# A change to a kernel

A Trainium2 kernel in raw Bass. Each change is traced through the code before it is run; then its result is given, and at the end why.

## The inputs

From the reference program:

~~~python
D_MODEL = 1024
BATCH = 1
SEQ = 128
DEPTH = 1
DEC_BATCH = 1
DEC_SEQ = 512
PAST_LEN = 128
GRID_W = 64
N_HEADS = 8
N_KV_HEADS = 2
GROUP = N_HEADS // N_KV_HEADS
HEAD_DIM = 64
ATTN_WIDTH = N_HEADS * HEAD_DIM
KV_WIDTH = N_KV_HEADS * HEAD_DIM
WINDOW = 128
BLOCK = 128
ROPE_THETA = 10000.0
AXIS_DIM = HEAD_DIM // 2
AXIS_FREQS = AXIS_DIM // 2
CONV_CH = D_MODEL - ATTN_WIDTH
CONV_K = 31
CONV_PAD = CONV_K // 2
IN_WIDTH = ATTN_WIDTH + 2 * KV_WIDTH + 2 * CONV_CH
MIX_WIDTH = ATTN_WIDTH + CONV_CH
N_KEYS = 128
N_EXPERTS = N_KEYS * N_KEYS
PEER_HEADS = 8
PEER_QDIM = 256
PEER_HALF = PEER_QDIM // 2
PEER_TOPK = 16
PEER_TOKEN_BLOCK = 128
EPS = 1e-6
kernel_name = "hybrid_dit_swa_conformer_peer_step"
_drawn_inputs = setup_inputs
def setup_inputs(seed: int = 0) -> dict:
    key = jax.random.key(seed)
    ks = jax.random.split(key, 24)
    f = jnp.float32
    n = lambda k, shape, s: jax.random.normal(k, shape, f) * s
    return {
        "x_prompt": n(ks[0], (BATCH, SEQ, D_MODEL), 1.0),
        "x_sample": n(ks[1], (DEC_BATCH, DEC_SEQ, D_MODEL), 1.0),
        "cache_k": n(ks[2], (DEC_BATCH, DEPTH, PAST_LEN, N_KV_HEADS, HEAD_DIM), 1.0),
        "cache_v": n(ks[3], (DEC_BATCH, DEPTH, PAST_LEN, N_KV_HEADS, HEAD_DIM), 1.0),
        "c": n(ks[4], (DEC_BATCH, D_MODEL), 1.0),
        "c_ctx": n(ks[5], (D_MODEL,), 1.0),
        "norm1": 1.0 + n(ks[6], (DEPTH, D_MODEL), 0.01),
        "norm2": 1.0 + n(ks[7], (DEPTH, D_MODEL), 0.01),
        "w_ada": n(ks[8], (DEPTH, D_MODEL, 6 * D_MODEL), 0.5 * D_MODEL ** -0.5),
        "b_ada": n(ks[9], (DEPTH, 6 * D_MODEL), 0.02),
        "w_in": n(ks[10], (DEPTH, D_MODEL, IN_WIDTH), D_MODEL ** -0.5),
        "w_out": n(ks[11], (DEPTH, MIX_WIDTH, D_MODEL), MIX_WIDTH ** -0.5),
        "q_norm": 1.0 + n(ks[12], (DEPTH, HEAD_DIM), 0.01),
        "k_norm": 1.0 + n(ks[13], (DEPTH, HEAD_DIM), 0.01),
        "attn_sink": n(ks[14], (DEPTH, N_HEADS), 0.5),
        "conv_dw": n(ks[15], (DEPTH, CONV_K, CONV_CH), CONV_K ** -0.5),
        "conv_dw_b": n(ks[16], (DEPTH, CONV_CH), 0.02),
        "conv_ln_g": 1.0 + n(ks[17], (DEPTH, CONV_CH), 0.01),
        "conv_ln_b": n(ks[18], (DEPTH, CONV_CH), 0.02),
        "conv_pw": n(ks[19], (DEPTH, CONV_CH, CONV_CH), CONV_CH ** -0.5),
        "peer_wq": n(ks[20], (DEPTH, D_MODEL, PEER_HEADS * PEER_QDIM), D_MODEL ** -0.5),
        "peer_keys": n(ks[21], (DEPTH, PEER_HEADS, 2, N_KEYS, PEER_HALF), PEER_HALF ** -0.5),
        "peer_u": n(ks[22], (DEPTH, N_EXPERTS, D_MODEL), D_MODEL ** -0.5),
        "peer_v": n(ks[23], (DEPTH, N_EXPERTS, D_MODEL), 1.0),
    }
def setup_inputs(seed=0):
    import zlib
    import numpy as np
    out = dict(_drawn_inputs(seed))
    spreads = {}
    factors = {'cache_k': 3.197,
     'cache_v': 11.356,
     'norm1': 5.718,
     'norm2': 11.131,
     'q_norm': 8.0,
     'k_norm': 5.518,
     'attn_sink': 8.0,
     'conv_dw_b': 4.348,
     'conv_ln_g': 36.58,
     'conv_ln_b': 17.754}
    for name, (base, spread) in spreads.items():
        noise = np.random.default_rng([zlib.crc32(name.encode()), seed]).standard_normal(out[name].shape)
        drawn = base * np.exp(spread * noise) if base else spread * noise
        out[name] = __import__('jax').numpy.asarray(drawn.astype(out[name].dtype))
    for name, factor in factors.items():
        out[name] = (out[name] * factor).astype(out[name].dtype)
    return out
~~~

## The kernel

This version passes the check below. Parts that the changes do not touch are left out, as marked.

~~~python
from contextlib import ExitStack
import concourse.bass as bass
from concourse import mybir
F32 = mybir.dt.float32
F32R = mybir.dt.float32r
BF16 = mybir.dt.bfloat16
U32 = mybir.dt.uint32
ACT = mybir.ActivationFunctionType
ALU = mybir.AluOpType
AX_X = mybir.AxisListType.X
P = 128
D = 1024
# ... lines 13 to 15 left out
TILES = N // P
TP = TILES - 1
ORDER = (4, 3, 2, 1, 0)
N_GATHER = 2
N_DENSE = TILES - N_GATHER
ND = N_DENSE * P
HEADS, KV, HD = 8, 2, 64
# ... lines 23 to 32 left out
KEYS = 128
# ... lines 34 to 45 left out
    at = [starts[i] + j for i0, n, w0, w1 in ID_RUNS for i in range(i0, i0 + n) for j in range(w0, w1)]
# ... lines 47 to 52 left out
ADA_G = 4
# ... lines 54 to 79 left out
C_ID, C_SEL, C_ROT, C_MASK, C_IOTA, C_SUM, C_COS, C_SIN, C_AT = 0, 128, 130, 258, 898, 1026, 1028, 1540, 2052
C_END = C_AT + CAND
# ... lines 82 to 88 left out
GR = 4
GB = 16
JB = 8
STEPS = KEYS // JB
TG = 32
NG = ND // TG
QUAD = 4
GELU_AT = 84
# ... lines 97 to 103 stand in the diff
    for t, pair in ((TP, 0), (0, 0), (TP, 1), (0, 1), *((t, pair) for t in range(1, T_L // P) for pair in range(QC // 2))):
        if t == TP:
            spans, m0 = [(0, True, TP, 1)], 2
        elif t == 0:
            spans, m0 = [(0, True, 0, 2), (2, False, 0, 1)], 2
        elif t == T_L // P - 1:
            spans, m0 = [(0, False, 0, 1), (1, True, t - 1, 2)], 0
        else:
# ... lines 112 to 118 left out
def build(nc, x_in, wblk, vecs, consts, kctx, vctx, keys, table, ublk, vtab, y_out, o_k, o_v):
    ctx = ExitStack()
    with ctx:
        def sb(name, shape, dt=F32):
            return ctx.enter_context(nc.sbuf_tensor(name, shape, dt))
        def sem(name):
            return ctx.enter_context(nc.semaphore(name))
        x = sb("x", [P, DC, N])
        vec = sb("vec", [P, V_END])
        con = sb("con", [P, C_END])
        ones = sb("ones", [P, P])
        mod = sb("mod", [P, 48, 2])
        gain = sb("gain", [P, 2, 2, DC])
        qshift = sb("qshift", [P, 2, 2])
        scond = sb("scond", [P, DC, COLS])
        idxu = sb("idxu", [P, TILES, SLOTS], U32)
        gw = sb("gw", [P, TILES, SLOTS])
        ef = sb("ef", [P, TILES, SLOTS])
        h2tok = sb("h2tok", [P, N_GATHER, D])
        bestf = sb("bestf", [P, TILES, 2, TOP])
        top = sb("top", [P, TILES, TOP])
        topi = sb("topi", [P, TILES, TOP], U32)
        topf = sb("topf", [P, TILES, TOP], BF16)
        den = sb("den", [P, TILES * PH])
        rr = sb("rr", [P, QK, KV * TILES])
        mx, nm, sd, rs, es, rd = (sb(n, [P, 3, 4]) for n in ("mx", "nm", "sd", "rs", "es", "rd"))
        warm = sb("warm", [P, 1])
        ixr = sb("ixr", [P, 2, 8], U32)
        av, ge, cf = (sb(n, [P, GB]) for n in ("av", "ge", "cf"))
# ... lines 148 to 154 stand in the diff
            for k in shape:
                n *= k
            flat = slab[:, c0:c0 + n]
            names = "abcd"[:len(shape)]
            if len(shape) == 1:
                return flat
            return flat.rearrange(f"p ({' '.join(names)}) -> p {' '.join(names)}", **dict(zip(names, shape)))
        h = view(0, DC, N)
# ... lines 163 to 189 left out
        hit_early, hit_late = view(13824, TILES, N_EARLY, EARLY), view(14624, TILES, CAND, EARLY)
        place_early, place_late = (view(c0, TILES * EARLY * n // 2).bitcast(BF16).rearrange("p (t n k) -> p t n k", t=TILES, n=n)
                                   for c0, n in ((22784, N_EARLY), (23184, CAND)))
        half_early, half_late = view(22784, TILES, EARLY, N_EARLY // 2), view(23184, TILES, EARLY, CAND // 2)
        cand, cand2, eid = view(17824, TILES, CAND), view(18080, TILES, CAND), view(35456, TILES, CAND)
        last_early, last_late = view(35712, N_GATHER, N_EARLY, EARLY), view(36032, N_GATHER, CAND, EARLY)
        half_last_early, half_last_late = view(37312, N_GATHER, EARLY, N_EARLY // 2), view(37472, N_GATHER, EARLY, CAND // 2)
        ex = view(18608, TILES, PH, TOP)
# ... lines 198 to 204 stand in the diff
        gbuf = view(19456, 2, KEYS, TG)
        uraw, vraw = view(5120, 2, 2, DC, P), view(19456, 2, 2, D)
        rows = view(11264, GR, 2 * D)
        gin = view(33792, 2, NG, QUAD * TG)
        wgt = view(36864, 4, ND)
        scaled_out = view(33792, 4 * N_DENSE, P)
        slab_at = nc.lookup_mloc(slab).addr
        def split(name, c0, shape):
            return nc.alloc_sbuf_tensor_at(name, shape, F32R, offset=slab_at + 4 * c0)
        whi, uhi, vhi = split("whi", 0, [P, 2, ND]), split("uhi", 768, [P, 2, DC, P]), split("vhi", 3072, [P, 2, D])
        ulo, vlo, wlo = split("ulo", 5120, [P, 4, DC, P]), split("vlo", 19456, [P, 4, D]), split("wlo", 36864, [P, 4, ND])
# ... lines 216 to 218 left out
        hhi, hlo = split("hhi", 27648, [P, DC, ND]), split("hlo", 30720, [P, DC, ND])
        g_dram = nc.dram_tensor("g_dram", [KEYS // QUAD, P, NG, QUAD * TG], F32).ap()
        psum = ctx.enter_context(nc.psum_tensor("psum", [P, 8, 512], F32))
        def bank(b, n=1):
            return psum[:, b:b + n, :].rearrange("p a n -> p (a n)")
        ld_vec = sem("ld_vec"); ld_x = sem("ld_x"); ld_con = sem("ld_con"); ld_sel = sem("ld_sel"); ld_key = sem("ld_key"); cond_zero = sem("cond_zero"); ones_set = sem("ones_set"); cond_set = sem("cond_set")
        mod_set = sem("mod_set"); row_copied = sem("row_copied"); ada_tp = sem("ada_tp"); blk_done = sem("blk_done")
        squares = sem("squares"); sums = sem("sums"); sums_read = sem("sums_read"); inverse = sem("inverse"); root = sem("root"); piled = sem("piled"); x_squared = sem("x_squared")
        scaled = sem("scaled"); h_ready = sem("h_ready"); lin_act = sem("lin_act"); lin_dve = sem("lin_dve"); spread = sem("spread")
        znorm = sem("znorm"); rd_set = sem("rd_set"); root_summed = sem("root_summed"); root_inverse = sem("root_inverse"); rooted = sem("rooted"); rot_done = sem("rot_done"); rot_read = sem("rot_read"); qk_ready = sem("qk_ready"); sc_done = sem("sc_done")
        sc_read = sem("sc_read"); mx_ready = sem("mx_ready"); ex_done = sem("ex_done"); p_ready = sem("p_ready"); tp_done = sem("tp_done")
        tp_read = sem("tp_read"); pv_done = sem("pv_done"); attn_ready = sem("attn_ready"); conv_step = sem("conv_step")
        centred = sem("centred"); yscaled = sem("yscaled"); y_ready = sem("y_ready"); sk_done = sem("sk_done"); sk_read = sem("sk_read")
        slot_summed = sem("slot_summed"); less_set = sem("less_set"); exped = sem("exped"); picked = sem("picked"); found = sem("found"); looked = sem("looked")
# ... lines 233 to 239 stand in the diff
        ix_copied = sem("ix_copied"); dots = sem("dots"); gelued = sem("gelued"); coef = sem("coef");
        summed = sem("summed"); evacuated = sem("evacuated"); fin_tp = sem("fin_tp"); fin_read = sem("fin_read"); fin_scaled = sem("fin_scaled"); fin_added = sem("fin_added"); stored = sem("stored")
        kv_stored = sem("kv_stored")
        lead_in = [sem(f"lead_in{i}") for i in range(N_LEAD)]
        ring_in = [sem(f"ring_in{i}") for i in range(RING)]
        u_in, v_in, g_in, g_out = ([sem(f"{n}{i}") for i in range(2)] for n in ("u_in", "v_in", "g_in", "g_out"))
        row_in = [sem(f"row_in{i}") for i in range(GR)]
        block = ctx.enter_context(nc.Block())
        def V(col, n=1):
            return vec[:, col:col + n]
        ident = con[:, C_ID:C_ID + P]
# ... lines 251 to 254 left out
        def first_token(n):
            return g_group(n * BATCH // TG) * TG + n * BATCH % TG
        def by_vector(n):
            return BATCH // 2 if n in FETCH_IN else 0
        def final_bank(k, half):
            own = [2 + 2 * ORDER[N_GATHER + n] for n in range(N_DENSE)]
            return {(0, 0): 0, (0, 1): 1, (2, 1): own[0], (1, 0): own[0] + 1, (1, 1): own[1], (2, 0): 0,
                    (3, 1): own[1] + 1, (3, 0): 1, (4, 1): own[0], (4, 0): own[0] + 1}[k, half]
# ... lines 263 to 268 left out
        def _(sp):
# ... lines 270 to 284 left out
            sp.dma_start(con[:, 0:C_ROT], consts[:, 0:C_ROT]).then_inc(ld_sel, 16)
# ... lines 286 to 290 left out
            for dst, src in ((con[:, C_ROT:], consts[:, C_ROT:]), (kc, kctx), (vc, vctx)):
# ... lines 292 to 295 left out
            vv = vtab.rearrange("(i j two) n -> j i (two n)", i=KEYS, two=2)
# ... lines 297 to 323 left out
            quads = KEYS // QUAD
# ... lines 325 to 329 left out
            sp.wait_ge(dense_looked, 2 * N_DENSE)
# ... lines 331 to 342 left out
            sp.wait_ge(g_laid, ND // 4)
# ... lines 344 to 357 left out
            for n in range(N_DENSE - 1):
# ... lines 359 to 361 left out
            sp.wait_ge(fin_added, 4 * N_DENSE)
            store(TILES - 1, slice(4, DC))
            sp.wait_ge(fin_read, DC * N_GATHER + 4 * N_DENSE)
# ... lines 365 to 367 left out
        def _(pe):
# ... lines 369 to 382 left out
            def ada_turn(rows_, b, g):
                for j in range(ADA_G):
                    col = 2 * (ADA_G * g + j)
# ... lines 386 to 458 left out
            def rotate(c, turns):
# ... lines 460 to 463 left out
                pe.matmul(psum[:, 6, :], con[:, C_ROT:C_ROT + P], z[:, c, 0:T_L], start=True, stop=True).then_inc(rot_done, 1)
# ... lines 465 to 510 left out
            def score(un):
# ... lines 512 to 514 left out
                for cc in range(2):
# ... lines 516 to 518 left out
                    for at, own, t0, m in spans:
                        for g in range(KV):
                            part = slice(HD * g, HD * g + HD)
# ... lines 522 to 536 left out
            def values(un):
# ... lines 538 to 542 left out
                for at, own, t0, m in spans:
                    for j in range(m):
                        for g in range(KV):
                            v = vtok[:, t0 + j, HD * g:HD * g + HD] if own else vc[:, HD * g:HD * g + HD]
                            last = pe.matmul(psum[HD * g:HD * g + HD, 1 + 2 * (un % 2), 0:2 * P], v,
# ... lines 548 to 551 left out
            def conv_sum(src, b, chunks):
                for c in range(chunks):
                    pe.matmul(psum[:, b, :], ones[:], src[:, c, 0:512], start=(c == 0), stop=(c == chunks - 1))
                    last = pe.matmul(psum[:, b + 1, 0:NY - 512], ones[:], src[:, c, 512:NY], start=(c == 0), stop=(c == chunks - 1))
# ... lines 556 to 586 left out
            def out_block(j):
# ... lines 588 to 591 left out
                for c in range(DC):
                    if not j and c == DC - 1:
                        pe.wait_ge(mix_lo, DC)
                    for k, (w, m) in enumerate(((ohi[:, j % 2], mhi), (ohi[:, j % 2], mlo), (olo[:, j % 2], mhi))):
                        for part in range(2):
                            last = pe.matmul(lin[j % 2][:, 512 * part:512 * part + half_cols], w[:, c, :], m[:, c, half_cols * part:half_cols * (part + 1)],
# ... lines 598 to 619 left out
            def key_scores(b, i=None):
# ... lines 621 to 628 left out
                for k, t in enumerate(ORDER):
                    b0 = 4 + 2 * (b % 2) + k // 4
                    last = pe.matmul(psum[:, b0, (k % 4) * P:(k % 4 + 1) * P], q[:, at, t * P:(t + 1) * P], kt, start=True, stop=True)
# ... lines 632 to 643 left out
            def tile_turn(k):
                t = ORDER[k]
                for half in range(2):
                    for c in range(4):
                        last = pe.transpose(psum[:, 2 + half, c * P:(c + 1) * P], h[:, 4 * half + c, t * P:(t + 1) * P], ident)
# ... lines 649 to 659 left out
            for k in range(N_DENSE):
                pe.wait_ge(picked, 1)
                pe.wait_ge(dense_looked, 2 * (k + 1))
                pe.wait_ge(slot_summed, 1 + N_SUMMED * (PH - 1))
                pe.transpose(psum[:, SLOT_BANK[k], 0:P], ef[:, N_GATHER + k, :], ident)
                pe.transpose(psum[:, SLOT_BANK[k], P:2 * P], gw[:, N_GATHER + k, :], ident).then_inc(by_slot, 1)
            pe.wait_ge(mod_set, GROUPS1 + 1 + N_MID)
            pe.wait_ge(h2_tok, 2 * N_GATHER)
# ... lines 668 to 676 stand in the diff
                        pe.wait_ge(hot_d_set, FETCH_IN.index(at) + 1)
                if b >= 4:
                    pe.wait_ge(g_laid, b - 3)
                for m in range(4):
                    last = pe.matmul(psum[:, 4 + b % 4, m * P:(m + 1) * P], hot_a[:, at % 2, 4 * half + m, :], hot_b[:, at % 2, 4 * half + m, :], start=True, stop=True)
                last.then_inc(g_made, 1)
                if b == ND // 8:
                    pe.wait_ge(slot_set, N_DENSE)
                    pe.wait_ge(hsplit, 2)
                    pe.wait_ge(ulo_set, 2)
                if b >= ND // 8:
                    n, c, k = early[b - ND // 8]
                    w, m = ((uhi[:, n], hhi), (uhi[:, n], hlo), (ulo[:, n], hhi))[k]
                    last = pe.matmul(psum[:, n, 0:ND], w[:, c, :], m[:, c, :], start=(c == 0 and k == 0), stop=(c == DC - 1 and k == 2))
                    if c == DC - 1 and k == 2:
                        last.then_inc(act_done, 1)
            def activations(n, jj):
# ... lines 694 to 698 left out
                for c in range(DC):
                    for w, m in ((uhi[:, b], hhi), (uhi[:, b], hlo), (ulo[:, jj % 4], hhi)):
                        last = pe.matmul(psum[:, b, 0:ND], w[:, c, :], m[:, c, :], start=(m_ == 0), stop=(m_ == 3 * DC - 1))
                        m_ += 1
                last.then_inc(act_done, 1)
            def outputs(n, jj, start, stop):
# ... lines 705 to 707 left out
                for t in range(N_DENSE):
                    part = slice(t * P, (t + 1) * P)
                    for half in range(2):
                        cols = slice(512 * half, 512 * (half + 1))
                        for k, (w, m) in enumerate(((whi[:, b], vhi[:, b]), (whi[:, b], vlo[:, r]), (wlo[:, r], vhi[:, b]))):
                            last = pe.matmul(psum[:, 2 + 2 * t + half, :], w[:, part], m[:, cols], start=start and k == 0, stop=stop and k == 2)
                last.then_inc(out_done, 1)
            def first_outputs(t):
                part = slice(t * P, (t + 1) * P)
                for half in range(2):
                    cols = slice(512 * half, 512 * (half + 1))
                    for k, (w, m) in enumerate(((whi[:, 0], vhi[:, 0]), (whi[:, 0], vlo0), (wlo[:, 0], vhi[:, 0]))):
                        last = pe.matmul(psum[:, 2 + 2 * t + half, :], w[:, part], m[:, cols], start=k == 0, stop=False)
# ... lines 721 to 726 left out
            pe.wait_ge(g_laid, ND // 4 - 2)
            first_outputs(1)
            pe.wait_ge(g_laid, ND // 4)
# ... lines 730 to 742 left out
            outputs(KEYS - 1, JB - 1, False, True)
            def turn(k, half):
                for c in range(4):
                    last = pe.transpose(psum[:, final_bank(k, half), c * P:(c + 1) * P], final_src(k)[:, (4 * half + c) * P:(4 * half + c + 1) * P], ident)
# ... lines 747 to 767 left out
        def _(act):
            def add_shift(half, col, chunks=range(DC)):
                for c in chunks:
                    act.wait_ge(scaled, DC * half + c + 1)
                    act.activation(h[:, c, 0:T_L], h[:, c, 0:T_L], ACT.Identity, bias=mod[:, col + c, 0:1])
                    act.activation(h[:, c, T_L:N], h[:, c, T_L:N], ACT.Identity, bias=mod[:, col + c, 1:2]).then_inc(h_ready, 1)
# ... lines 774 to 781 left out
            def copy_rows(done, dst, b):
                act.wait_ge(blk_done, done)
                act.copy(dst, psum[:, b, :]).then_inc(row_copied, 1)
# ... lines 785 to 793 left out
            for b, (kind, c) in enumerate(IN_KINDS):
                act.wait_ge(blk_done, in_done(b))
                src = lin[b % 2][:, 0:N]
                if kind == "v":
                    act.copy(vtok.rearrange("p t n -> p (t n)"), src).then_inc(lin_act, 1)
                elif kind in "kq":
                    act.copy(z[:, c, :], src)
# ... lines 801 to 807 left out
                if b in MID_TURN:
                    g = MID_TURN[b]
                    act.wait_ge(ada_tp, GROUPS1 + g + 1)
                    for j in range(ADA_G):
                        col = M_G1 + ADA_G * g + j
# ... lines 813 to 830 left out
            def lay(un):
# ... lines 832 to 834 left out
                for j in range(4):
                    k, at = 4 * un + j, 2 * (j % 2) + j // 2
                    act.wait_ge(tp_done, k + 1)
                    act.copy(pt[:, un % 2, 0:nk, at, :], psum[:, 2 * (k % 2), 0:nk * P].rearrange("p (k n) -> p k n", k=nk)).then_inc(tp_read, 1)
            def mixed(un):
                t, pair, _, _, _ = UNITS[un]
                act.wait_ge(pv_done, un + 1)
                act.copy(mix[:, 2 * pair:2 * pair + 2, t * P:(t + 1) * P],
                         psum[:, 1 + 2 * (un % 2), 0:2 * P].rearrange("p (h n) -> p h n", h=2)).then_inc(attn_ready, 1)
# ... lines 844 to 853 left out
            def gate(c):
                act.wait_ge(yscaled, c + 1)
                act.activation(y[:, c, :], y[:, c, :], ACT.Silu, bias=V(V_LB + c), scale=V(V_LG + c)).then_inc(y_ready, 1)
# ... lines 857 to 864 left out
            for c in range(QC):
                act.copy(mhi[:, c], mix[:, c]).then_inc(mix_hi, 1)
            def out_lead(j):
# ... lines 868 to 871 left out
                act.copy(ohi[:, j % 2], ring[:, seq % RING]).then_inc(out_hi, 1)
            for b in range(N_PW):
                act.wait_ge(blk_done, S_PW + b + 1)
                act.copy(mhi[:, QC + b], lin[b % 2][:, 0:N]).then_inc(mix_hi, 1)
# ... lines 876 to 878 left out
            for j in range(N_OUT):
# ... lines 880 to 883 left out
                act.activation(xg[:, j, 0:T_L], x[:, j, 0:T_L], ACT.Copy, scale=gain[:, 1, 0, j:j + 1])
                act.activation(xg[:, j, T_L:N], x[:, j, T_L:N], ACT.Copy, scale=gain[:, 1, 1, j:j + 1]).then_inc(xg_ready, 1)
            act.wait_ge(inverse, 3)
            act.activation(rb[:, 0:N], rb[:, 0:N], ACT.Sqrt).then_inc(root, 1)
            def finish_query(j):
                act.wait_ge(blk_done, S_WQ + j + 1)
                act.copy(qshift[:, j, :], lin[j][:, N:N + 2]).then_inc(q_shift, 1)
                act.wait_ge(q_shift, j + 1)
                act.wait_ge(q_scaled, j + 1)
                act.activation(q[:, j, 0:T_L], q[:, j, 0:T_L], ACT.Identity, bias=qshift[:, j, 0:1])
                act.activation(q[:, j, T_L:N], q[:, j, T_L:N], ACT.Identity, bias=qshift[:, j, 1:2]).then_inc(lin_act, 1)
# ... lines 895 to 899 left out
            act.copy(hhi[:], h[:, :, 0:ND]).then_inc(hsplit, 1)
            def query(b):
# ... lines 902 to 904 left out
                act.copy(q[:, b % RING, :], lin[b % 2][:, 0:N]).then_inc(lin_act, 1)
            def weights_of(head):
                act.wait_ge(topk_step, head * HEAD_STEPS + 1 + TOP_STEPS)
                act.activation(best_less, top[:, :, 0], ACT.Copy, scale=-1.0).then_inc(less_set, 1)
                act.wait_ge(less_set, head + 1)
                for t in range(TILES):
                    last = act.activation(ex[:, t, head, :], top[:, t, :], ACT.Exp, bias=best_less[:, t:t + 1],
                                          accum_out=den[:, t * PH + head:t * PH + head + 1])
                last.then_inc(exped, 1)
            def sum_slots(head, tiles):
                for k in tiles:
                    t = N_GATHER + k
                    act.wait_ge(valued, head * TILES + k + 1)
                    for pick in range(TOP):
                        at = head * TOP + pick
                        src = hit_early[:, t, :, pick] if pick < EARLY else hit_late[:, t, :, pick - EARLY]
                        last = act.activation(src, src, ACT.Copy, accum_out=ef[:, t, at:at + 1])
# ... lines 922 to 932 left out
            def token_rows(k):
                for half in range(2):
                    act.wait_ge(h2_tp, 2 * k + half + 1)
                    act.copy(h2tok[:, k, 512 * half:512 * (half + 1)], psum[:, 2 + half, :]).then_inc(h2_tok, 1)
            def u_lead(n, jj, first=False):
# ... lines 938 to 940 left out
                act.copy(uhi[:, jj % 2], uraw[:, jj // 2 % 2, jj % 2]).then_inc(uhi_set, 1)
# ... lines 942 to 947 left out
                u_lead(n, n, True)
            sum_slots(PH - 2, range(N_SUMMED))
            weights_of(PH - 1)
            for g in range(2):
                copy_rows(S_ADA3 + ADA_G * (g + 1), modrow[2][:, g], g)
            token_rows(1)
            act.activation(warm[:], ones[:, 0:1], ACT.Gelu)
            for k in range(N_DENSE):
# ... lines 956 to 977 stand in the diff
                if not (first and jj < 2):
                    act.wait_ge(out_done, n - 1)
                act.copy(vhi[:, jj % 2, :], vraw[:, jj // 2 % 2, jj % 2, :]).then_inc(vhi_set, 1)
# ... lines 981 to 996 stand in the diff
                    act.wait_ge(g_out[group % 2], 16 * (group // 2))
                    act.wait_ge(quad_in[group % 2], 16 * (group // 2))
                act.copy(gbuf[:, group % 2, :, 4 * m:4 * m + 4],
                         psum[:, 4 + b % 4, :].rearrange("p (t k) -> p k t", t=4)).then_inc(g_laid, 1)
                if b == GELU_AT:
                    gelu(0, 0)
                elif b == GELU_AT + 3:
                    u_lead(2, 2)
                elif b == ND // 4 - 3:
                    act.wait_ge(v_first, 16)
                    act.copy(vhi[:, 0, :], v_raw0).then_inc(vhi_set, 1)
                elif b == ND // 4 - 2:
                    act.wait_ge(w_first, 1)
                    act.copy(whi[:, 0, P:ND], wgt[:, 0, P:ND]).then_inc(whi_first, 1)
            act.wait_ge(g_laid, ND // 4)
            act.copy(gin[:, 0, g_group(NG - 1), :].rearrange("p (k t) -> p k t", t=TG), gbuf[:, (NG - 1) % 2, 0:QUAD, :]).then_inc(g_in[0], 32)
            gelu(1, 1)
            act.wait_ge(w_set, 1)
            act.copy(whi[:, 0, 0:P], wgt[:, 0, 0:P]).then_inc(whi_set, 1)
            u_lead(3, 3)
            def w_lead(n, jj):
                act.wait_ge(w_set, n + 1)
                act.copy(whi[:, jj % 2, :], wgt[:, jj % 4, :]).then_inc(whi_set, 1)
            def coefficients(n, jj, static=False):
                for e in range(2):
# ... lines 1022 to 1026 left out
                    act.activation(cf[:, at:at + 1], gwf[:, g_col], ACT.Copy, scale=ge[:, at:at + 1]).then_inc(coef, 1)
# ... lines 1028 to 1045 left out
            for jj in range(JB):
                n = KEYS - JB + jj
# ... lines 1048 to 1053 left out
            def evacuate(k):
                act.copy(final_src(k), bank(2 + 2 * ORDER[k], 2)).then_inc(evacuated, 1)
            def scale_out(n, turned):
                k = N_GATHER + n
                act.wait_ge(fin_tp, turned)
                for j in range(4):
                    act.activation(scaled_out[:, 4 * n + j, :], psum[:, final_bank(k, 1), j * P:(j + 1) * P], ACT.Copy, scale=final_x(k, 4 + j)[1]).then_inc(fin_scaled, 1)
            act.wait_ge(out_done, KEYS)
# ... lines 1062 to 1069 left out
        def _(v):
            steps = [0]
            def step(ins):
                steps[0] += 1
                return ins.then_inc(dve_step, 1)
            def settle():
                v.wait_ge(dve_step, steps[0])
            def read_mod(k, b, n, col):
                v.wait_ge(ada_tp, GROUPS1 - 1 + k)
                bias = V(V_BADA + col, n).unsqueeze(2).broadcast_to([P, n, 2])
                v.tensor_tensor(mod[:, col:col + n, :], psum[:, b, 0:2 * n].rearrange("p (c k) -> p c k", k=2), bias, ALU.add).then_inc(mod_set, 1)
                v.wait_ge(mod_set, GROUPS1 - 1 + k)
            def norm_gain(half, scale_col, norm_col):
                for k in range(2):
                    step(v.scalar_tensor_tensor(out=gain[:, half, k, :], in0=mod[:, scale_col:scale_col + DC, k], scalar=1.0,
                                                in1=V(norm_col, DC), op0=ALU.add, op1=ALU.mult))
                settle()
            def inverse_mean(k, r, src, width):
                v.wait_ge(sums, k)
                v.tensor_scalar(r, src, 1.0 / width, EPS, ALU.mult, ALU.add).then_inc(sums_read, 1)
                v.wait_ge(sums_read, k)
                v.reciprocal(r, r).then_inc(inverse, 1)
            def read_pair(g):
                v.wait_ge(ada_tp, g + 1)
                pair = slice(2 * g, 2 * g + 2)
                bias = V(V_BADA, 2 * DC).rearrange("p (s c) -> p s c", s=2)[:, :, pair].unsqueeze(3).broadcast_to([P, 2, 2, 2])
                v.tensor_tensor(mod[:, 0:2 * DC, :].rearrange("p (s c) k -> p s c k", s=2)[:, :, pair, :],
                                psum[:, TURN_BANK[g], 2 * ADA_G * g:2 * ADA_G * (g + 1)].rearrange("p (s c k) -> p s c k", s=2, c=2), bias, ALU.add).then_inc(mod_set, 1)
                v.wait_ge(mod_set, g + 1)
                step(v.scalar_tensor_tensor(out=gain[:, 0, :, pair], in0=mod[:, M_SC1 + 2 * g:M_SC1 + 2 * g + 2, :].rearrange("p c k -> p k c"), scalar=1.0,
                                            in1=V(V_NORM1 + 2 * g, 2).unsqueeze(1).broadcast_to([P, 2, 2]), op0=ALU.add, op1=ALU.mult))
                settle()
            def rms_scale(half, root_k, chunks=range(DC)):
                v.wait_ge(root, root_k)
                for c in chunks:
                    v.scalar_tensor_tensor(out=h[:, c, 0:T_L], in0=x[:, c, 0:T_L], scalar=gain[:, half, 0, c:c + 1], in1=rb[:, 0:T_L],
                                           op0=ALU.mult, op1=ALU.mult)
                    v.scalar_tensor_tensor(out=h[:, c, T_L:N], in0=x[:, c, T_L:N], scalar=gain[:, half, 1, c:c + 1], in1=rb[:, T_L:N],
                                           op0=ALU.mult, op1=ALU.mult).then_inc(scaled, 1)
            def taps(c, k0, k1):
                for k in range(k0, k1):
                    src, dst = gl[:, c, k:k + NY], rb if k % 2 else y[:, c, :]
                    w = V(V_CW + TAPS * c + k)
                    if k == 0:
                        ins = v.tensor_scalar(dst, src, w, V(V_CB + c), ALU.mult, ALU.add)
                    elif k == 1:
                        v.wait_ge(conv_step, TAP_OPS * c)
                        ins = v.tensor_scalar(dst, src, w, None, ALU.mult)
                    else:
                        v.wait_ge(conv_step, TAP_OPS * c + k - 1)
                        ins = v.scalar_tensor_tensor(out=dst, in0=src, scalar=w, in1=dst, op0=ALU.mult, op1=ALU.add)
# ... lines 1121 to 1151 left out
            def unit_root(c):
                v.wait_ge(spread, c + 1)
                v.scalar_tensor_tensor(out=z[:, c, :], in0=z[:, c, :], scalar=V(V_QG if c else V_KG), in1=stat[:, 0:N],
                                       op0=ALU.mult, op1=ALU.mult).then_inc(znorm, 1)
# ... lines 1156 to 1159 left out
            def place_turn(c):
                v.wait_ge(rot_done, c + 1)
                v.tensor_tensor(rope[:, c % 2, 1, :], psum[:, 6, :], con[:, C_SIN:C_SIN + T_L], ALU.mult).then_inc(rot_read, 1)
# ... lines 1163 to 1226 left out
            v.tensor_scalar(rb, bank(2, 2)[:, 0:NY], 1.0 / (CC * P), None, ALU.mult).then_inc(sums_read, 1)
# ... lines 1228 to 1250 left out
            for c in range(CC):
                v.tensor_tensor(y[:, c, :], y[:, c, :], rb, ALU.mult).then_inc(yscaled, 1)
# ... lines 1253 to 1280 left out
            def scale_query(j):
                v.wait_ge(q_shift, j + 1)
                v.tensor_tensor(q[:, j, :], lin[j][:, 0:N], rb[:, 0:N], ALU.mult).then_inc(q_scaled, 1)
# ... lines 1284 to 1295 left out
            def search(i, first):
# ... lines 1297 to 1327 left out
                for s_ in range(2):
                    def sc(t):
                        return psum[:, 4 + 2 * s_ + t // 4, (t % 4) * P:(t % 4 + 1) * P]
# ... lines 1331 to 1338 left out
                for i0, rows_, w in RUNS:
                    shape = [P, TILES, rows_, w]
                    tk(v.tensor_tensor(cand[:, :, at:at + rows_ * w].rearrange("p h (r w) -> p h r w", r=rows_),
                                       best[:, :, 0, i0:i0 + rows_].unsqueeze(3).broadcast_to(shape),
                                       best[:, :, 1, 0:w].unsqueeze(2).broadcast_to(shape), ALU.add))
# ... lines 1344 to 1351 left out
                def place_of(place, n, k0):
                    each = [P, TILES, n, EARLY]
                    v.tensor_tensor(place, count[:, 0:n].unsqueeze(1).broadcast_to(each), topf[:, :, k0:k0 + EARLY].unsqueeze(2).broadcast_to(each),
# ... lines 1355 to 1368 left out
            step(v.tensor_copy(iota8[:], con[:, C_IOTA:C_IOTA + KEYS].unsqueeze(2).broadcast_to([P, KEYS, BATCH])))
            v.tensor_copy(count, con[:, C_AT:C_AT + CAND].unsqueeze(2).broadcast_to([P, CAND, EARLY])).then_inc(topk_step, 1)
# ... lines 1371 to 1373 left out
            def tried_numbers(k):
                t = N_GATHER + k
                for hit, place, n in ((hit_early, place_early, N_EARLY), (hit_late, place_late, CAND)):
                    v.tensor_tensor(hit[:, t], place[:, t], eid[:, t, 0:n].unsqueeze(2).broadcast_to([P, n, EARLY]), ALU.mult).then_inc(tried, 1)
            def dense_numbers(k):
                t = N_GATHER + k
                for part, hit in enumerate((hit_early, hit_late)):
                    at = (PH - 1) * TOP + EARLY * part
                    v.wait_ge(tried, 2 * k + part + 1)
# ... lines 1383 to 1393 left out
            step(v.reciprocal(den[:], den[:]))
# ... lines 1395 to 1397 left out
            v.tensor_tensor(gw[:].rearrange("p t (h k) -> p (t h) k", h=PH), exh, den[:].unsqueeze(2).broadcast_to([P, TILES * PH, TOP]), ALU.mult)\
# ... lines 1399 to 1403 left out
            def split_number(k):
                t = ORDER[N_GATHER + k]
                part = slice(t * P, (t + 1) * P)
                v.wait_ge(slot_number, k + 1)
                step(v.tensor_scalar(e1u[:], eT[:, part], 7, None, ALU.logical_shift_right))
                step(v.tensor_scalar(e2u[:], eT[:, part], KEYS - 1, None, ALU.bitwise_and))
            def number_halves(k):
                t = ORDER[N_GATHER + k]
                part = slice(t * P, (t + 1) * P)
# ... lines 1413 to 1419 stand in the diff
            def late_sums():
                v.wait_ge(folded_early, PH)
                v.wait_ge(folded, N_GATHER * PH)
                for part, half in enumerate((half_last_early, half_last_late)):
                    at = (PH - 1) * TOP + EARLY * part
                    v.tensor_reduce(ef[:, 0:N_GATHER, at:at + EARLY], half, AX_X, ALU.add).then_inc(looked, 1)
            def row_numbers():
                v.wait_ge(looked, 2 * PH)
# ... lines 1428 to 1431 left out
            def hot_batch(n):
                col, b = first_token(n), n % 2
                if n >= 2:
                    v.wait_ge(hot_b_set, n - 1)
                if n - 2 in FETCH_IN:
                    v.wait_ge(hot_d_set, FETCH_IN.index(n - 2) + 1)
                v.tensor_tensor(same[b], iota8[:], e2b[:, col:col + BATCH].unsqueeze(1).broadcast_to([P, KEYS, BATCH]), ALU.is_equal).then_inc(same_set, 1)
                if n >= 2:
                    v.wait_ge(g_made, 2 * n - 2)
                wide = [P, BATCH, KEYS]
                v.tensor_tensor(hot_a[:, b], con[:, C_IOTA:C_IOTA + KEYS].unsqueeze(1).broadcast_to(wide),
                                e1T[:, col:col + BATCH].unsqueeze(2).broadcast_to(wide), ALU.is_equal).then_inc(hot_a_set, 1)
                m = by_vector(n)
                if m:
                    v.wait_ge(same_set, n + 1)
                    v.tensor_tensor(hot_b[:, b, 0:m].rearrange("p t k -> p k t"), same[b][:, :, 0:m],
                                    gT[:, col:col + m].unsqueeze(1).broadcast_to([P, KEYS, m]), ALU.mult).then_inc(hot_d_set, 1)
            for k in range(N_DENSE):
                v.wait_ge(slot_set, k + 1)
                for n in range(k * P // BATCH, (k + 1) * P // BATCH):
                    hot_batch(n)
                    within = n % (P // BATCH)
                    if k + 1 < N_DENSE:
                        if within == 9:
                            split_number(k + 1)
                        elif within == 10:
                            number_halves(k + 1)
                        elif within == 11:
# ... lines 1460 to 1471 left out
            def weigh(n, jj):
# ... lines 1473 to 1476 left out
                v.tensor_tensor(wb, wb, gin[:, jj // QUAD, :, m * TG:(m + 1) * TG], ALU.mult).then_inc(w_set, 1)
            def dot(n, jj, k, e):
                sl = 2 * jj + e
                v.wait_ge(row_in[sl % GR], 8 * n - 8 * (jj % (GR // 2)) + 16)
                v.scalar_tensor_tensor(out=rows[:, sl % GR, 0:D], in0=rows[:, sl % GR, 0:D], scalar=1.0, in1=h2tok[:, k, :],
                                       op0=ALU.mult, op1=ALU.mult, accum_out=av[:, sl:sl + 1]).then_inc(dots, 1)
            def add_row(n, jj, k, e, fresh=False):
                sl = 2 * jj + e
                v.wait_ge(coef, 2 * n + (e + 1))
                if fresh:
                    v.tensor_scalar(accs[k][:, e, :], rows[:, sl % GR, D:2 * D], cf[:, sl:sl + 1], None, ALU.mult).then_inc(row_used, 1)
                    return
                v.wait_ge(row_used, 2 * n + e)
                v.scalar_tensor_tensor(out=accs[k][:, e, :], in0=rows[:, sl % GR, D:2 * D], scalar=cf[:, sl:sl + 1], in1=accs[k][:, e, :],
                                       op0=ALU.mult, op1=ALU.add).then_inc(row_used, 1)
            def first_block():
# ... lines 1493 to 1499 left out
                v.tensor_tensor(wb[:, per:], wb[:, per:], gin[:, 0, per:, 0:TG], ALU.mult).then_inc(w_first, 1)
# ... lines 1501 to 1504 left out
                v.tensor_tensor(wlo[:, 0, P:ND], wgt[:, 0, P:ND], whi[:, 0, P:ND].bitcast(F32), ALU.subtract).then_inc(wlo_first, 1)
                v.wait_ge(g_in[0], 32)
                v.tensor_tensor(wb[:, 0:per], wb[:, 0:per], gin[:, 0, 0:per, 0:TG], ALU.mult).then_inc(w_set, 1)
# ... lines 1508 to 1512 left out
                v.wait_ge(g_made, ND // 4)
# ... lines 1514 to 1550 left out
            def take(k, half, turned):
                v.wait_ge(fin_tp, turned)
                for j in range(4):
                    xc, scale = final_x(k, 4 * half + j)
                    v.scalar_tensor_tensor(out=xc, in0=psum[:, final_bank(k, half), j * P:(j + 1) * P], scalar=scale, in1=xc, op0=ALU.mult, op1=ALU.add).then_inc(fin_read, 1)
# ... lines 1556 to 1563 left out
        def _(pool):
            pool.memset(scond[:], 0.0).then_inc(cond_zero, 1)
            pool.memset(ones[:], 1.0).then_inc(ones_set, 1)
            def look_up(i, order, hit_early, hit_late, half_early, half_late):
# ... lines 1568 to 1572 left out
                pool.tensor_scalar(bestf[:, :, 0, :], bestf[:, :, 0, :], float(KEYS), None, ALU.mult).then_inc(number_step, 1)
                pool.wait_ge(number_step, i * NUMBER_STEPS + 2)
                at = 0
                for i0, rows_, w0, w1 in ID_RUNS:
                    w = w1 - w0
                    shape = [P, TILES, rows_, w]
                    pool.tensor_tensor(eid[:, :, at:at + rows_ * w].rearrange("p h (r w) -> p h r w", r=rows_),
                                       bestf[:, :, 0, i0:i0 + rows_].unsqueeze(3).broadcast_to(shape),
                                       bestf[:, :, 1, w0:w1].unsqueeze(2).broadcast_to(shape), ALU.add).then_inc(number_step, 1)
# ... lines 1582 to 1586 left out
                part = slice(0, len(order))
                each = [P, len(order), N_EARLY, EARLY]
                pool.tensor_tensor(hit_early[:, part], place_early[:, part], eid[:, part, 0:N_EARLY].unsqueeze(3).broadcast_to(each), ALU.mult).then_inc(valued_early, 1)
                for k, t in enumerate(order):
                    pool.tensor_tensor(hit_late[:, t], place_late[:, t], eid[:, t, :].unsqueeze(2).broadcast_to([P, CAND, EARLY]), ALU.mult).then_inc(valued, 1)
# ... lines 1592 to 1598 left out
            pool.tensor_tensor(hlo[:], h[:, :, 0:ND], hhi[:].bitcast(F32), ALU.subtract).then_inc(hsplit, 1)
# ... lines 1600 to 1608 left out
            def fetch_row(sl, half, half_col):
                pool.sem_inc(paced_pool, 1)
                pool.indirect_dma_start(out=rows[:, sl % GR, :], out_offset=None, in_=table,
                                        in_offset=bass.IndirectOffsetOnAxis(ap=ixr[:, half, half_col:half_col + 1], axis=0)).then_inc(row_in[sl % GR], 16)
            def fetch_pair(n, jj, copies, static=False):
                q_ = jj % JB
                half = q_ // 4
                if q_ % 4 == 0:
                    pool.tensor_copy(ixr[:, half, :], idxf[:, 2 * n:2 * n + 8] if static else idxf[:, bass.ds(2 * n, 8)]).then_inc(ix_copied, 1)
                    pool.wait_ge(ix_copied, copies)
                for e in range(2):
                    sl = 2 * q_ + e
                    pool.wait_ge(row_used, 2 * n + (e + 1 - GR))
                    fetch_row(sl, half, sl % 8)
            pool.wait_ge(row_copied, (N_ADA1 + N_ADA2 + N_ADA3) // ADA_G)
            pool.wait_ge(ada_tp, GROUPS1 + 1 + N_MID)
            pool.wait_ge(hsplit, 2)
            pool.wait_ge(h2_tok, 2 * N_GATHER)
            for n in range(NB):
                col, b, m = first_token(n), n % 2, by_vector(n)
                if n % (P // BATCH) == 0:
                    pool.wait_ge(slot_set, n * BATCH // P + 1)
# ... lines 1631 to 1638 stand in the diff
                    pool.wait_ge(ix_copied, 1)
                if n in FETCH_IN:
                    for sl in (2 * FETCH_IN.index(n), 2 * FETCH_IN.index(n) + 1):
                        fetch_row(sl, 0, sl)
            pool.wait_ge(uhi_set, 4)
            pool.wait_ge(ulo_set, 3)
            pool.tensor_tensor(ulo[:, 3], uraw[:, 1, 1], uhi[:, 1].bitcast(F32), ALU.subtract).then_inc(ulo_set, 1)
            for n in range(2, JB + 1):
# ... lines 1647 to 1650 left out
            for jj in range(JB - 1):
                n = KEYS - JB + jj + 1
                fetch_pair(n, jj + 1, n // 4 + 1, True)
            for n in range(N_DENSE):
# ... lines 1655 to 1659 left out
def constants():
    import numpy as np
    con = np.zeros((P, C_END), np.float32)
    con[:, C_ID:C_ID + P] = np.eye(P)
    for j in range(0, P, COLS):
        con[j, C_SEL] = con[j + 1, C_SEL + 1] = 1.0
# ... lines 1666 to 1672 left out
    con[:, C_ROT:C_ROT + P] = turn
    q, k = np.arange(P)[:, None], np.arange(P)[None, :]
    con[:, C_MASK + P:C_MASK + 2 * P] = np.where(k >= q, 0.0, MASKED)
    con[:, C_MASK + 3 * P:C_MASK + 4 * P] = np.where(k <= q, 0.0, MASKED)
    con[:, C_IOTA:C_IOTA + KEYS] = np.arange(KEYS)
    con[:, C_AT:C_AT + CAND] = rank_ranges()
    for g in range(KV):
        con[HD * g:HD * g + HD, C_SUM + g] = 1.0
# ... lines 1681 to 1685 left out
    con[:, C_COS:C_COS + T_L] = np.cos(ang)
    con[:, C_SIN:C_SIN + T_L] = np.sin(ang)
    return con
def kernel(x_prompt, x_sample, cache_k, cache_v, c, c_ctx, norm1, norm2, w_ada, b_ada, w_in, w_out, q_norm, k_norm, attn_sink,
# ... lines 1690 to 1719 left out
    def put(col, x):
        x = np.asarray(x)
        vecs[:, col:col + x.shape[1]] = x
# ... lines 1723 to 1733 left out
    put(V_SINK, np.broadcast_to(np.asarray(attn_sink[0])[by_pair][None], (P, HEADS)))
    ins = {
# ... lines 1736 to 1743 left out
        "ublk": np.ascontiguousarray(np.asarray(peer_u[0]).reshape(KEYS, KEYS // 2, 2, DC, P).transpose(1, 4, 2, 3, 0)).reshape(KEYS // 2, P, 2 * D),
# ... lines 1745 to 1757 left out
~~~

## The check

Each version is built for the chip and then run in the instruction-level simulator with its race detector on. The run must end, and the outputs must be finite and agree with the reference within bounds. A version can fail by a data race, a semaphore race, a deadlock, NaN or inf, wrong values, a read of memory that it has not written, or a refusal by the build. The simulator fills memory that was never written with NaN and refuses most reads of bytes that still belong to an earlier tile. The race detector takes semaphore waits and drains, with what follows from them, as order. Queue order serves between TensorE's matmuls and transposes, except in the row-tile case below; on another engine it does not order a compute instruction's write after an earlier compute instruction's read, whatever the distance. It also counts as data races, when nothing orders them, two engines on one PSUM bank and 32-partition quadrant, reads included; two matmuls from different row tiles of one tiling mode into one bank and quadrant; and two Pool instructions in which different Q7 cores both read or both write the same 16 partitions, the cores being counted from each operand's start partition. A wait on an engine's compute instruction covers its earlier compute instructions. Most reads of SBUF or PSUM bytes last written under another tensor's name are refused, padding included.

## Change 1, to the kernel above

~~~diff
--- before.py
+++ after.py
@@ -97,7 +97,6 @@
 BATCH = 8
 NB = ND // BATCH
 FETCH_IN = (2, 3)
-OWN = BATCH - 1
 SLOT_BANK = (4, 5, 7)
 def attention_units():
     units = []
@@ -148,7 +147,7 @@
         eT = sb("eT", [P, ND], U32)
         iota8 = sb("iota8", [P, KEYS, BATCH], BF16)
         e2b = sb("e2b", [P, ND], BF16)
-        e1T, e2T, gT = (sb(n, [P, ND]) for n in ("e1T", "e2T", "gT"))
+        e1T, gT = (sb(n, [P, ND]) for n in ("e1T", "gT"))
         slab = sb("slab", [P, 38400])
         def view(c0, *shape):
             n = 1
@@ -198,7 +197,6 @@
         count = view(19248, CAND * EARLY // 2).bitcast(BF16).rearrange("p (n k) -> p n k", n=CAND)
         accs = (view(9216, 2, D), view(23552, 2, D))
         e1u, e2u = (view(n, P).bitcast(U32) for n in (0, P))
-        gnT, away = view(38016, ND), view(2816, 2, KEYS)
         same = [view(c0, KEYS * BATCH // 2).bitcast(BF16).rearrange("p (k t) -> p k t", t=BATCH) for c0 in (256, 37248)]
         v_raw0 = view(35584, D)
         hot_a, hot_b = view(9216, 2, BATCH, P), view(3072, 2, BATCH, P)
@@ -233,7 +231,7 @@
         ranked = sem("ranked"); folded = sem("folded"); number_step = sem("number_step"); valued = sem("valued"); valued_early = sem("valued_early"); folded_early = sem("folded_early"); h2_tp = sem("h2_tp"); xg_ready = sem("xg_ready"); shift_laid = sem("shift_laid"); q_scaled = sem("q_scaled"); q_shift = sem("q_shift"); mix_hi = sem("mix_hi"); mix_lo = sem("mix_lo"); out_hi = sem("out_hi"); out_lo = sem("out_lo")
         h2_tok = sem("h2_tok"); dve_step = sem("dve_step"); topk_step = sem("topk_step"); paced = sem("paced")
         paced_pool = sem("paced_pool"); by_slot = sem("by_slot"); slot_number = sem("slot_number"); slot_set = sem("slot_set"); tried = sem("tried"); dense_looked = sem("dense_looked"); halves_set = sem("halves_set"); row_numbers_set = sem("row_numbers_set")
-        hot_a_set = sem("hot_a_set"); hot_b_set = sem("hot_b_set"); hot_c_set = sem("hot_c_set"); hot_d_set = sem("hot_d_set"); same_set = sem("same_set"); away_set = sem("away_set")
+        hot_a_set = sem("hot_a_set"); hot_b_set = sem("hot_b_set"); hot_d_set = sem("hot_d_set"); same_set = sem("same_set");
         g_made = sem("g_made"); v_first = sem("v_first"); w_first = sem("w_first"); whi_first = sem("whi_first"); wlo_first = sem("wlo_first"); quad_in = [sem("quad_in0"), sem("quad_in1")]; g_laid = sem("g_laid"); hsplit = sem("hsplit"); uhi_set = sem("uhi_set"); ulo_set = sem("ulo_set")
         vhi_set = sem("vhi_set"); vlo_set = sem("vlo_set"); act_done = sem("act_done"); gel_set = sem("gel_set"); w_set = sem("w_set")
         whi_set = sem("whi_set"); wlo_set = sem("wlo_set"); out_done = sem("out_done"); row_used = sem("row_used")
@@ -668,9 +666,7 @@
             early = [(n, c, k) for n in range(2) for c in range(DC) for k in range(3)]
             for b in range(ND // 4):
                 at, half = divmod(b, 2)
-                if half:
-                    pe.wait_ge(hot_c_set, at + 1)
-                else:
+                if not half:
                     pe.wait_ge(hot_a_set, at + 1)
                     pe.wait_ge(hot_b_set, at + 1)
                     if at in FETCH_IN:
@@ -956,22 +952,7 @@
                 t = ORDER[N_GATHER + k]
                 act.wait_ge(by_slot, k + 1)
                 act.copy(eT[:, t * P:(t + 1) * P], psum[:, SLOT_BANK[k], 0:P]).then_inc(slot_number, 1)
-                act.copy(gT[:, t * P:(t + 1) * P], psum[:, SLOT_BANK[k], P:2 * P])
-                act.activation(gnT[:, t * P:(t + 1) * P], psum[:, SLOT_BANK[k], P:2 * P], ACT.Copy, scale=-1.0).then_inc(slot_set, 1)
-            def distance(n):
-                if n % (P // BATCH) == 0:
-                    act.wait_ge(halves_set, n * BATCH // P + 1)
-                col = first_token(n) + OWN
-                if n >= 2:
-                    act.wait_ge(hot_c_set, n - 1)
-                act.activation(away[:, n % 2, :], con[:, C_IOTA:C_IOTA + KEYS], ACT.Abs, bias=e2T[:, col:col + 1], scale=-1.0).then_inc(away_set, 1)
-            def hot_row(n):
-                col = first_token(n) + OWN
-                act.wait_ge(away_set, n + 1)
-                if n >= 2:
-                    act.wait_ge(g_made, 2 * n - 2)
-                act.activation(hot_b[:, n % 2, OWN, :], away[:, n % 2, :], ACT.Relu, bias=gT[:, col:col + 1], scale=gnT[:, col:col + 1])\
-                    .then_inc(hot_c_set, 1)
+                act.copy(gT[:, t * P:(t + 1) * P], psum[:, SLOT_BANK[k], P:2 * P]).then_inc(slot_set, 1)
             gwf = gw[:].rearrange("p t s -> p (t s)")
             def v_lead(n, jj, first=False):
                 act.wait_ge(v_in[jj // 2 % 2], n * 4 - 4 * (jj % 4) + 16)
@@ -981,16 +962,7 @@
             def gelu(n, jj):
                 act.wait_ge(act_done, n + 1)
                 act.activation(wgt[:, jj % 4, :], psum[:, jj % 2, 0:ND], ACT.Gelu).then_inc(gel_set, 1)
-            act.wait_ge(slot_set, N_DENSE)
-            for n in range(2):
-                distance(n)
-            hot_row(0)
             for b in range(ND // 4):
-                at, half = divmod(b, 2)
-                if not half and at + 2 < NB:
-                    distance(at + 2)
-                if half and at + 1 < NB:
-                    hot_row(at + 1)
                 group, m = divmod(b, TG // 4)
                 act.wait_ge(g_made, b + 1)
                 if m == 0 and group >= 2:
@@ -1413,7 +1385,6 @@
                 settle()
                 step(v.tensor_copy(e1T[:, part], e1u[:]))
                 step(v.tensor_copy(e2b[:, part], e2u[:]))
-                step(v.tensor_copy(e2T[:, part], e2u[:]))
             def halves_ready():
                 settle()
                 v.sem_inc(halves_set, 1)
@@ -1631,8 +1602,8 @@
                 if n >= 2:
                     pool.wait_ge(g_made, 2 * n - 2)
                 pool.wait_ge(same_set, n + 1)
-                pool.tensor_tensor(hot_b[:, b, m:OWN].rearrange("p t k -> p k t"), same[b][:, :, m:OWN],
-                                   gT[:, col + m:col + OWN].unsqueeze(1).broadcast_to([P, KEYS, OWN - m]), ALU.mult).then_inc(hot_b_set, 1)
+                pool.tensor_tensor(hot_b[:, b, m:BATCH].rearrange("p t k -> p k t"), same[b][:, :, m:BATCH],
+                                   gT[:, col + m:col + BATCH].unsqueeze(1).broadcast_to([P, KEYS, BATCH - m]), ALU.mult).then_inc(hot_b_set, 1)
                 if n == FETCH_IN[0]:
                     pool.wait_ge(row_numbers_set, 1)
                     pool.tensor_copy(ixr[:, 0, :], idxf[:, 0:8]).then_inc(ix_copied, 1)
~~~

### Trace

1. The diff, hunk by hunk.
- `OWN` (7) is removed.
- `e2T` is removed; `e1T` and `gT` stay.
- Views `gnT` (slab 38016..38400) and `away` (2816..3072) are removed.
- Semaphores `hot_c_set` and `away_set` are removed.
- PE: the odd half no longer waits on `hot_c_set`; even halves keep `hot_a_set`, `hot_b_set` and `hot_d_set`.
- Activation: the `gnT` copy, `distance`, `hot_row` and the prologue `act.wait_ge(slot_set, N_DENSE)` are removed. `slot_set` now rides on the `gT` copy.
- Vector: the `e2T` copy in `number_halves` is removed.
- Pool: the product covers rows `m:BATCH` instead of `m:OWN`.

2. Sizes. `N_GATHER` is 2 and `TILES` is 5 (`ORDER` has five entries), so `N_DENSE` = 3, `ND` = 384, `NB` = 48. The PE loop runs b = 0..95 into bank `4 + b % 4`.

3. Are all eight rows of `hot_b` written? For most n, `by_vector(n)` is 0, so Pool writes rows 0..7. For n = 2 and 3, m = 4: Vector writes 0:4 and Pool 4:8. Operands `[P, KEYS, 8]` or `[P, KEYS, 4]` match on both inputs and the output, all in SBUF. Row 7 now has a writer in every batch, with value gT × (key equals e2), the same one-hot value that the Relu form gave.

4. Does PE read row 7 after that write? The odd half reads `4 * half + m` = 4..7. The even half before it waited `hot_b_set >= at + 1`, and Pool increments once per n. At b = 1, 47 and 95 the wait was made one trip earlier on the same queue. Reads of `hot_b` are covered.

5. Is `hot_b` rewritten too early? Pool at n waits `g_made >= 2*n - 2`. For n = 2 that is 2, so b = 0 and 1 are finished; for n = 47 it is 92, so b = 90 and 91 of batch 45 are finished. This wait closes row 7 too. `same[b]` is rewritten by Vector after `hot_b_set >= n - 1`, which now covers the read of row 7.

6. Does `gT` still arrive in time? `slot_set` is incremented by the `gT` copy itself. Pool waits `slot_set >= n * BATCH // P + 1` at n = 0, 16, 32, and Vector waits `slot_set >= k + 1` before its batches. A batch's eight columns lie in the tile of its turn as before, with one extra column. The preceding `eT` copy is covered by the same count.

7. Steps on Vector: `steps[0]` is counted by `step`, so one copy fewer is consistent. `halves_ready` settles before the batches read `e1T` and `e2b`, and before `e1u`/`e2u` are rewritten.

8. Does the reuse of `hot_b[:, 0]` (3072..4096) by `vhi[:, 0]` hold? At b = 93 Activation has waited `g_made >= 94`; the last reader of slot 0 is batch 46, b = 92 and 93. Closed.

9. Which waits left with the removed blocks, and what else did they order? `hot_c_set >= 1` at b = 1 came from `hot_row(0)`, which stood after all three turns of the slot copies on Activation. Those copies read PSUM: `psum[:, SLOT_BANK[k], 0:P]` and `P:2 * P`, with `SLOT_BANK = (4, 5, 7)`. The g matmuls write banks 4, 5, 6, 7 at b = 0..3. So that wait also ordered PE's reuse of these banks after Activation's reads.

10. What orders b = 0, bank 4? PE waits `hot_b_set >= 1`; Pool's n = 0 follows `slot_set >= 1`, which completes after both k = 0 reads of bank 4. Ordered.

11. What orders b = 1, bank 5? Its matmuls write columns 0:512 with `start=True`. Activation reads bank 5 in turn k = 1, after `by_slot >= 2`, and signals `slot_number` = 2 and `slot_set` = 2.
- PE at b = 1: `if not half` is false; `b >= 4` is false; `b == ND // 8` (48) is false. No wait at all.
- PE at b = 0: `hot_a_set >= 1` and `hot_b_set >= 1`. `hot_a_set` comes from Vector's n = 0, behind `slot_set >= 1`. `hot_b_set` comes from Pool's n = 0, behind `slot_set >= 1` and `same_set >= 1`. Neither needs 2.
- PE before the loop: `mod_set`, and `h2_tok >= 4`, whose last increment is `token_rows(1)`, ahead of the slot copies on Activation. No cover.
- Vector's printed wait for the second turn is in `split_number(1)`, called at `within == 9`, after n = 0. The unprinted lines just before `hot_batch` cannot be read; nothing printed there requires `slot_set` 2.

12. Could a later wait rescue it? The first PE wait on later Activation work is `g_laid >= b - 3` at b = 4. The `slot_set >= N_DENSE` wait stands at b = 48. Both come after b = 1. Bank 7 has the same gap: b = 3 writes it, Activation reads it in turn k = 2, and PE at b = 2 waited only for `hot_a_set` and `hot_b_set` = 2, whose n = 1 work has no new `slot_set` wait.

13. Is that a fault even if Activation is usually finished by then? PE and Activation touch bank 5 on all four quadrants, with no chain of waits. The Trainium skill's PSUM page says a TensorE write and a ScalarE read of one bank and quadrant at once raise PSUM_COLLISION and return wrong data, and that nothing in the chip arbitrates. Here it is also the same columns, 0:256, so late reads would see products instead of slot numbers and weights. A detector that goes by waits reports the pair whatever the timing.

14. Remaining: no wait names a removed semaphore in the printed lines, so no hang is seen. `gbuf` writes still follow `g_made >= b + 1`, which carries the Vector and Pool work behind it. Dropping `gnT` and `away` frees bytes and leaves no printed reader.

15. Weighing. Row 7, its weights and its slot reuse are sound. The removed `hot_c_set` wait was also the only printed link between Activation's reads of banks 5 and 7 and PE's b = 1 and b = 3 writes. The pair on bank 5 is unordered on every schedule, so a data race is forecast first. The remaining doubt lies in the unprinted Vector lines before n = 0.

Verdict before the run: it fails with a data race (chance of passing: 9 in 100).

### Result

The version failed with a data race.

~~~text
PsumBankConflict: PSUM bank conflict (core 0): PE WRITE(psum) and the earlier Activation READ(psum) both use PSUM bank 5, partitions 0-31, and nothing orders them: the earlier instruction is Activation instruction #671 and engine PE is only synchronized with Activation instructions through #669.
Prior Instruction I-4784 : ACT TensorCopy out=[dt.float32@gT_set+128:[[384, 128], [1, 128]]] in=[dt.float32@psum_set+2688:[[4096, 128], [1, 128]]]  update:S[slot_set]++1
Current Instruction I-2432 :  PE Matmult out=[dt.float32@psum_set+2560:[[4096, 128], [1, 128]]] in=[dt.float32@slab_set+3584:[[38400, 128], [1, 128]], dt.float32@slab_set+9728:[[38400, 128], [1, 128]]] start_tensor_calc=True stop_tensor_calc=True tile_size=(128, 128) tile_position=(0, 0) 
~~~

## Trying a fix

Step 11 found this: Activation #671, updating `slot_set`, is the k = 1 `gT` copy from bank 5; PE, synchronized only through Activation #669, writes that bank at b = 1. A repair must supply `slot_set` 2 before b = 1 and 3 before step 12's bank 7; one wait serves both.

~~~diff
--- before.py
+++ after.py
@@ -672,4 +672,6 @@
                     if at in FETCH_IN:
                         pe.wait_ge(hot_d_set, FETCH_IN.index(at) + 1)
+                if b == 1:
+                    pe.wait_ge(slot_set, N_DENSE)
                 if b >= 4:
                     pe.wait_ge(g_laid, b - 3)
~~~

`slot_set` reaches 3 only after all three turns of Activation reads, so the banks 5 and 7 are free at b = 1 and b = 3. No cycle is seen: the turns need only `by_slot`, which PE has already signalled, and `hot_c_set` once imposed the same dependence. The remaining risk is another order that the removed Activation blocks supplied to left-out lines; the printed reuse of `hot_b` holds through `g_made`, that of `same` through `hot_b_set` and `hot_d_set`, and that of `gbuf` through `g_out` and `quad_in`. Chance of passing: 90 in 100.

The patched version passed the check.

The run confirms that the wait orders banks 5 and 7. The version was not run on a chip. The patch cures the fault but adds more order than needed: b = 1 needs `slot_set` 2, and 3 is needed only at b = 3, so b = 1 and b = 2 are also ordered behind the third turn without need, as they were before the change. The change stays whole. The `slot_set` wait at b = 48 now orders nothing new.

## Why change 1 failed

The deciding rule is in the Trainium skill's PSUM page: a TensorE write and a ScalarE read together on one bank and quadrant raise an error and can return wrong data. Before the change, `pe.wait_ge(hot_c_set, at + 1)` in the odd half kept Activation's reads of banks 5 and 7 ahead of the PE writes at b = 1 and b = 3, since `hot_row(0)` came after `act.wait_ge(slot_set, N_DENSE)`. A chip is exposed whenever the accesses meet, and a late read would also find overwritten columns; not run.

The trace in hindsight. The forecast was right, and step 11 decided it. Step 9 rightly named the removed `hot_c_set` wait as the former protection. The recounts in steps 2, 5 and 12 hold: banks 4 to 7 at b = 0 to 3, `g_made` 92 at n = 47, and the `slot_set >= N_DENSE` wait at b = 48.

Steps 11 and 15 left a doubt about unprinted Vector lines before n = 0. The message settles it, since those lines gave PE no order behind the second turn.

Step 12's second gap, bank 7 at b = 3, is the same omission. The patched version closes both with the one wait at b = 1.

To carry over. When a change removes a producer and its semaphore wait, list every earlier instruction on the producer's engine that the wait also ordered, and the work of other engines that the producer had itself waited for. In particular, look for PSUM reads whose banks the waiting engine writes next.
